# A change to a kernel

A Trainium2 kernel in Tile. Each change is traced through the code before it is run; then its result is given, and at the end why.

## The inputs

From the reference program:

~~~python
D_MODEL = 2048
BATCH = 1
SEQ = 256
DEPTH = 2
GRID_W = 64
N_MIXERS = 2
HEAD_DIM = 128
A_HEADS = 16
A_KV_HEADS = 4
ROPE_THETA = 10000.0
A_Q_BLOCK = 128
A_QKV_WIDTH = (A_HEADS + 2 * A_KV_HEADS) * HEAD_DIM
B_GROUPS = ((128, 1), (512, 4), (2048, 16))
B_HEADS_PER_GROUP = 8
B_Q_BLOCK = 64
B_WIDTH = len(B_GROUPS) * B_HEADS_PER_GROUP * HEAD_DIM
B_QKV_WIDTH = 3 * B_WIDTH
REL_BUCKETS = 32
REL_MAX_DISTANCE = 1024
D_FF = 5632
CONV_WIDTH = 3
EPS = 1e-6
NEG_INF = -1e30
N_A_LAYERS = (DEPTH + 1) // 2
N_B_LAYERS = DEPTH // 2
kernel_name = "hybrid_axial_gqa_dilated_convffn_encoder"
_drawn_inputs = setup_inputs
def setup_inputs(seed: int = 0) -> dict:
    key = jax.random.key(seed)
    ks = jax.random.split(key, 16)
    f32 = jnp.float32
    nrm = lambda k, shape, sc: jax.random.normal(k, shape, f32) * sc
    return {
        "x": jax.random.normal(ks[0], (BATCH, SEQ, D_MODEL), f32),
        "a_w_qkv": nrm(ks[1], (N_A_LAYERS, D_MODEL, A_QKV_WIDTH), D_MODEL ** -0.5),
        "a_w_o": nrm(ks[2], (N_A_LAYERS, A_HEADS * HEAD_DIM, D_MODEL), (A_HEADS * HEAD_DIM) ** -0.5),
        "a_q_gain": 1.0 + nrm(ks[3], (N_A_LAYERS, HEAD_DIM), 0.02),
        "a_k_gain": 1.0 + nrm(ks[4], (N_A_LAYERS, HEAD_DIM), 0.02),
        "b_w_qkv": nrm(ks[5], (N_B_LAYERS, D_MODEL, B_QKV_WIDTH), D_MODEL ** -0.5),
        "b_w_o": nrm(ks[6], (N_B_LAYERS, B_WIDTH, D_MODEL), B_WIDTH ** -0.5),
        "rel_bias": nrm(ks[7], (REL_BUCKETS, len(B_GROUPS) * B_HEADS_PER_GROUP), 0.5),
        "mix_norm": 1.0 + nrm(ks[8], (DEPTH, D_MODEL), 0.02),
        "ffn_norm": 1.0 + nrm(ks[9], (DEPTH, D_MODEL), 0.02),
        "w_up": nrm(ks[10], (DEPTH, D_MODEL, 2 * D_FF), D_MODEL ** -0.5),
        "conv_w": nrm(ks[11], (DEPTH, CONV_WIDTH, 2 * D_FF), CONV_WIDTH ** -0.5),
        "conv_b": nrm(ks[12], (DEPTH, 2 * D_FF), 0.01),
        "w_down": nrm(ks[13], (DEPTH, D_FF, D_MODEL), D_FF ** -0.5),
        "final_norm": 1.0 + nrm(ks[14], (D_MODEL,), 0.02),
    }
def setup_inputs(seed=0):
    import zlib
    import numpy as np
    out = dict(_drawn_inputs(seed))
    spreads = {}
    factors = {'a_q_gain': 8.0,
     'a_k_gain': 8.0,
     'mix_norm': 8.0,
     'conv_b': 5.507,
     'final_norm': 21.625,
     'ffn_norm': 4.929,
     'rel_bias': 3.565}
    for name, (base, spread) in spreads.items():
        noise = np.random.default_rng([zlib.crc32(name.encode()), seed]).standard_normal(out[name].shape)
        drawn = base * np.exp(spread * noise) if base else spread * noise
        out[name] = __import__('jax').numpy.asarray(drawn.astype(out[name].dtype))
    for name, factor in factors.items():
        out[name] = (out[name] * factor).astype(out[name].dtype)
    return out
~~~

## The kernel

This version passes the check below.

~~~python
from contextlib import ExitStack
import concourse.bass as bass
import concourse.tile as tile
from concourse import mybir
from concourse._compat import with_exitstack
F32 = mybir.dt.float32
F32R = mybir.dt.float32r
AF = mybir.ActivationFunctionType
ALU = mybir.AluOpType
AX = mybir.AxisListType
P = 128
D = 2048
NT = 256
NKT = D // P
EPS = 1e-6
NPAIR = 11
HALVES = ((0, 6), (6, 11))
SCALE = 128.0 ** -0.5
NRAW, NHL = 3, 3
AHEAD = 30
NWARM = 11
@with_exitstack
def tile_encoder(ctx: ExitStack, tc: tile.TileContext, x, xT, w_a, w_ao, q_gain, k_gain, w_b, w_bo,
                 rel_bias, gains, w_up, conv, w_down, final_norm, rope, ident_c, onehot, out):
    nc = tc.nc
    PS = bass.MemoryType.PSUM
    cpool = ctx.enter_context(tc.tile_pool(name="cpool", bufs=1))
    hpool = ctx.enter_context(tc.tile_pool(name="hpool", bufs=1))
    spool = ctx.enter_context(tc.tile_pool(name="spool", bufs=1))
    small = ctx.enter_context(tc.tile_pool(name="small", bufs=2))
    accp = ctx.enter_context(tc.tile_pool(name="accp", bufs=4, space=PS))
    psp = ctx.enter_context(tc.tile_pool(name="psp", bufs=4, space=PS))
    dpool = ctx.enter_context(tc.tile_pool(name="dpool", bufs=1, space=bass.MemoryType.DRAM))
    ident = cpool.tile([P, P], F32, name="ident")
    gain = cpool.tile([P, 4, NKT], F32, name="gain")
    nhalf = cpool.tile([P, 8], F32, name="nhalf")
    act0 = cpool.tile([P, 8], F32, name="act0")
    nc.gpsimd.memset(nhalf, -0.5)
    nc.scalar.dma_start(gain, gains)
    nc.scalar.activation(act0, nhalf, AF.Copy)
    nc.gpsimd.dma_start(ident, ident_c)
    h = hpool.tile([P, 2, D], F32, name="h")
    uid = [0]
    def nm(s):
        uid[0] += 1
        return f"{s}_{uid[0]}"
    def ps_tile():
        return psp.tile([P, 512], F32, tag="ps", name=nm("ps"))
    turn = [0]
    def copy(o, i):
        turn[0] ^= 1
        if turn[0]:
            nc.scalar.activation(o, i, AF.Copy)
        else:
            nc.vector.tensor_copy(o, i)
    pending = []
    def start(gen):
        if next(gen, StopIteration) is not StopIteration:
            pending.append(gen)
    def step():
        while pending:
            if next(pending[0], StopIteration) is not StopIteration:
                return
            pending.pop(0)
    def drain():
        while pending:
            step()
    def feed(accs, lhs, kg, wap, first, last, by_m=False, pieces=1, mid=None):
        raw = spool.tile([P, 4, 512], F32, tag="raw", name=nm("raw"), bufs=NRAW)
        rawf, w = raw.rearrange("p a c -> p (a c)"), 2048 // pieces
        for i in range(pieces):
            nc.sync.dma_start(rawf[:, i * w:(i + 1) * w], wap[:, i * w:(i + 1) * w])
            if mid is not None:
                mid(i)
        def mms(order):
            for m, kt in order:
                (wh, wl), j = hls[kt // 2], kt % 2
                xh, xl = lhs[4 * kg + kt]
                st, sp = first and kt == 0, last and kt == 3
                c = slice(m * P, (m + 1) * P)
                nc.tensor.matmul(accs[m], xh[:, c], wh[:, j, :], start=st, stop=False)
                nc.tensor.matmul(accs[m], xh[:, c], wl[:, j, :], start=False, stop=False)
                nc.tensor.matmul(accs[m], xl[:, c], wh[:, j, :], start=False, stop=sp)
        hls = []
        for s in range(2):
            wh = spool.tile([P, 2, 512], F32R, tag="wh", name=nm("wh"), bufs=NHL)
            wl = spool.tile([P, 2, 512], F32R, tag="wl", name=nm("wl"), bufs=NHL)
            r = raw[:, 2 * s:2 * s + 2, :]
            with tc.high_priority(offset=AHEAD):
                for i in range(max(pieces // 2, 1)):
                    c = slice(i, i + 1) if pieces == 4 else slice(0, 2)
                    nc.scalar.activation(wh[:, c], r[:, c], AF.Copy)
                    nc.vector.tensor_tensor(wl[:, c], r[:, c], wh[:, c].bitcast(F32), ALU.subtract)
            hls.append((wh, wl))
            if not by_m:
                mms([(m, kt) for kt in (2 * s, 2 * s + 1) for m in range(2)])
                step()
        if by_m:
            mms([(m, kt) for m in range(2) for kt in range(4)])
    def new_acc():
        return [accp.tile([P, 512], F32, tag="acc", name=nm("acc")) for _ in range(2)]
    def project(w, n, lhs, kgs, by_m=False):
        accs = new_acc()
        for i, kg in enumerate(kgs):
            end = i == len(kgs) - 1
            feed(accs, lhs, kg, w[n, kg], i == 0, end, by_m and end)
        return accs
    def project2(w, n0, n1, lhs, kgs, late, first_done, hook=None):
        a0, a1 = new_acc(), new_acc()
        early = len(kgs) - late
        for k, part in enumerate((range(early), range(early, len(kgs)))):
            if k == 1:
                drain()
            for accs, n in ((a0, n0), (a1, n1)):
                for i in part:
                    kg = kgs[i]
                    mid = hook and hook(n == n0, kg)
                    feed(accs, lhs, kg, w[n, kg], i == 0, i == len(kgs) - 1,
                         pieces=4 if hook and i < 2 else 2 if hook else 1, mid=mid)
                if k == 1 and n == n0:
                    first_done(a0)
        return a1
    def split(hi, lo, src):
        if lo is None:
            copy(hi, src)
            return
        nc.scalar.activation(hi, src, AF.Copy)
        nc.vector.tensor_tensor(lo, src, hi.bitcast(F32), ALU.subtract)
    def split_scaled(hi, lo, src, sc):
        nc.scalar.activation(hi, src, AF.Copy, scale=sc)
        if lo is None:
            return
        nc.vector.scalar_tensor_tensor(lo, src, sc, hi.bitcast(F32), ALU.mult, ALU.subtract)
    def mm3(o, lhsT, rhs, ls, rs, start, stop):
        (lh, ll), (rh, rl) = lhsT, rhs
        if ll is None:
            nc.tensor.matmul(o, lh[ls], rh[rs], start=start, stop=stop)
            return
        nc.tensor.matmul(o, lh[ls], rh[rs], start=start, stop=False)
        nc.tensor.matmul(o, lh[ls], rl[rs], start=False, stop=False)
        nc.tensor.matmul(o, ll[ls], rh[rs], start=False, stop=stop)
    def pair_tile(pool, shape, tag, bufs=1, whole=False):
        if whole:
            return pool.tile(shape, F32, tag=tag + "h", name=nm(tag), bufs=bufs), None
        return tuple(pool.tile(shape, F32R, tag=tag + c, name=nm(tag + c), bufs=bufs) for c in "hl")
    def new_slot(kt):
        return (hpool.tile([P, NT], F32R, tag=f"ah{kt}", name=nm("ah")),
                hpool.tile([P, NT], F32R, tag=f"al{kt}", name=nm("al")))
    def new_slots(kts):
        return {kt: new_slot(kt) for kt in kts}
    def sumsq_cols(ss, n, junk):
        for m in range(2):
            nc.scalar.activation(junk(), h[:, m, n * 512:(n + 1) * 512], AF.Square,
                                 accum_out=ss[:, m, n:n + 1])
    def transpose_cols(hT, n, g):
        for kp in range(2):
            if kp:
                yield
            t = ps_tile()
            for j in range(2):
                kt = 4 * n + 2 * kp + j
                for m in range(2):
                    nc.tensor.transpose(t[:, j * NT + m * P:j * NT + (m + 1) * P],
                                        h[:, m, kt * P:(kt + 1) * P], ident)
            for j in range(2):
                kt = 4 * n + 2 * kp + j
                hi = hpool.tile([P, NT], F32R, tag=f"xh{kt}", name=nm("xh"))
                lo = hpool.tile([P, NT], F32R, tag=f"xl{kt}", name=nm("xl"))
                split_scaled(hi, lo, t[:, j * NT:(j + 1) * NT], gain[:, g, kt:kt + 1])
                hT[kt] = (hi, lo)
    def late_transpose(hT, n, g):
        for _ in range(2):
            yield
        yield from transpose_cols(hT, n, g)
    def rsqrt_mean(dst, ss, n):
        w = ss.shape[-1]
        ms = small.tile([P, w], F32, tag="ms", name=nm("ms"))
        nc.vector.tensor_scalar(ms, ss, 1.0 / n, EPS, op0=ALU.mult, op1=ALU.add)
        nc.gpsimd.tensor_tensor(dst, ms, nhalf[:, :w], ALU.pow)
    warm = spool.tile([P, 2, 512], F32R, tag="wl", name="warm", bufs=NHL)
    nc.vector.memset(warm[:, 0, :].bitcast(F32), 0.0)
    wps = ps_tile()
    for _ in range(NWARM):
        nc.tensor.matmul(wps, warm[:, 0, :P], warm[:, 0, :], start=True, stop=True)
    def finish_rstd(ss):
        tot = small.tile([P, 2], F32, tag="tot", name=nm("tot"))
        nc.vector.tensor_reduce(tot, ss, axis=AX.X, op=ALU.add)
        rstd = small.tile([P, 2], F32, tag="rstd", name=nm("rstd"))
        rsqrt_mean(rstd, tot, D)
        return rstd
    def add_residual(accs, n):
        for m in range(2):
            hs = h[:, m, n * 512:(n + 1) * 512]
            nc.vector.tensor_tensor(hs, accs[m], hs, ALU.add)
    def new_ss():
        return small.tile([P, 2, 4], F32, tag="ss", name=nm("ss"))
    def junk_of(pool):
        return lambda: pool.tile([P, 512], F32, tag="junk", name=nm("junk"))
    def ffn(l, hT, ss_in, g_next, last, side=None):
        with tc.tile_pool(name=nm("fpool"), bufs=1) as fp:
            junk = junk_of(fp)
            shifted = fp.tile([P, 2, 512], F32, name=nm("shifted"))
            nc.gpsimd.memset(shifted, 0.0)
            rstd = finish_rstd(ss_in)
            part = small.tile([P, 2], F32, tag="part", name=nm("part"), bufs=1)
            hTn, ss = {}, new_ss()
            if last:
                fin = fp.tile([P, D], F32, name="fin")
                nc.gpsimd.dma_start(fin, final_norm.partition_broadcast(P))
            blocks = [b for p in range(NPAIR) for b in (p, NPAIR + p)]
            rows, taps = [], []
            def load_row():
                if blocks:
                    rows.append(fp.tile([1, 4 * 512], F32, tag="row", name=nm("row")))
                    nc.gpsimd.dma_start(rows[0], conv[l, blocks.pop(0)])
            def load_taps():
                if rows:
                    taps.append(fp.tile([P, 4, 512], F32, tag="taps", name=nm("taps")))
                    nc.gpsimd.partition_broadcast(taps[0].rearrange("p a c -> p (a c)"), rows.pop())
                    load_row()
            load_row()
            load_taps()
            def up_post(accs, cg=None, after=None):
                u = fp.tile([P, 2, 512], F32, tag="u", name=nm("u"), bufs=2)
                for m in range(2):
                    nc.scalar.activation(u[:, m, :], accs[m], AF.Copy, scale=rstd[:, m:m + 1])
                yield
                nc.sync.dma_start(shifted[1:P, 0, :], u[0:P - 1, 1, :])
                nc.sync.dma_start(shifted[0:P - 1, 1, :], u[1:P, 0, :])
                w = taps.pop()
                cv = cg if cg is not None else fp.tile([P, 2, 512], F32, tag="cv", name=nm("cv"))
                b = fp.tile([P, 2, 512], F32, tag="b", name=nm("b"))
                c = fp.tile([P, 2, 512], F32, tag="c", name=nm("c"))
                nc.gpsimd.tensor_tensor(b, u, w[:, 0:2, :], ALU.mult)
                nc.gpsimd.tensor_tensor(b, b, w[:, 3:4, :].to_broadcast([P, 2, 512]), ALU.add)
                nc.vector.tensor_tensor(cv, u, w[:, 2:3, :].to_broadcast([P, 2, 512]), ALU.mult)
                yield
                yield
                nc.vector.tensor_tensor(c, shifted, w[:, 0:2, :], ALU.mult)
                load_taps()
                nc.vector.tensor_tensor(cv, cv, c, ALU.add)
                yield
                for m in range(2):
                    nc.vector.tensor_tensor(cv[:, m, :], cv[:, m, :], b[:, 1 - m, :], ALU.add)
                if cg is not None:
                    nc.scalar.activation(cv, cv, AF.Silu)
                if after is not None:
                    yield from after(cv)
            def glu(cg, cv, slots, k0):
                yield
                nc.vector.tensor_tensor(cg, cg, cv, ALU.mult)
                yield
                for cp in range(2):
                    yield
                    t = ps_tile()
                    for j in range(2):
                        for m in range(2):
                            c = 2 * cp + j
                            nc.tensor.transpose(t[:, j * NT + m * P:j * NT + (m + 1) * P],
                                                cg[:, m, c * P:(c + 1) * P], ident)
                    for j in range(2):
                        split(*slots[k0 + 2 * cp + j], t[:, j * NT:(j + 1) * NT])
            kgs = list(range(4))
            for hf, (p0, p1) in enumerate(HALVES):
                slots = {}
                for p in range(p0, p1):
                    slots.update(new_slots(range(4 * (p - p0), 4 * (p - p0) + 4)))
                    cg = fp.tile([P, 2, 512], F32, tag="cg", name=nm("cg"), bufs=2)
                    def after(cv, cg=cg, slots=slots, k0=4 * (p - p0)):
                        return glu(cg, cv, slots, k0)
                    if p == 0:
                        va = project2(w_up[l], p, NPAIR + p, hT, kgs, 1,
                                      lambda a, cg=cg: start(up_post(a, cg)))
                    else:
                        ga = project(w_up[l], p, hT, kgs)
                        start(up_post(ga, cg))
                        va = project(w_up[l], NPAIR + p, hT, kgs)
                    start(up_post(va, None, after))
                    if p == 1 and side is not None:
                        start(side())
                def done(accs, n):
                    if hf == 1 and last:
                        for m in range(2):
                            cols = slice(n * 512, (n + 1) * 512)
                            hs = h[:, m, cols]
                            nc.vector.tensor_tensor(hs, accs[m], hs, ALU.add)
                            if n < 3:
                                nc.scalar.activation(junk(), hs, AF.Square, accum_out=ss[:, m, n:n + 1])
                                nc.gpsimd.tensor_tensor(hs, hs, fin[:, cols], ALU.mult)
                            else:
                                nc.vector.scalar_tensor_tensor(junk(), hs, 1.0, hs, ALU.mult, ALU.mult,
                                                               accum_out=ss[:, m, n:n + 1])
                                finish(m)
                        if n == 2:
                            nc.vector.tensor_reduce(part, ss[:, :, :3], axis=AX.X, op=ALU.add)
                            nc.vector.tensor_scalar(part, part, 1.0 / D, EPS, op0=ALU.mult, op1=ALU.add)
                        return
                    add_residual(accs, n)
                    if hf == 1:
                        sumsq_cols(ss, n, junk)
                        start(late_transpose(hTn, n, g_next))
                def finish(m):
                    ms = small.tile([P, 1], F32, tag="ms", name=nm("ms"))
                    nc.vector.tensor_scalar(ms, ss[:, m, 3:4], 1.0 / D, part[:, m:m + 1],
                                            op0=ALU.mult, op1=ALU.add)
                    r = small.tile([P, 1], F32, tag="rstd", name=nm("rstd"))
                    nc.gpsimd.tensor_tensor(r, ms, nhalf[:, :1], ALU.pow)
                    for n in (3, 0, 1, 2):
                        hs = h[:, m, n * 512:(n + 1) * 512]
                        if n == 3:
                            nc.vector.scalar_tensor_tensor(hs, hs, r, fin[:, n * 512:(n + 1) * 512],
                                                           ALU.mult, ALU.mult)
                        elif n == 0 or m == 0:
                            nc.scalar.activation(hs, hs, AF.Copy, scale=r)
                        else:
                            nc.vector.tensor_scalar(hs, hs, r, None, op0=ALU.mult)
                        eng = nc.scalar if m == 1 and n % 2 == 0 else nc.sync
                        eng.dma_start(out.rearrange("(p m) c -> m p c", m=2)[m, :, n * 512:(n + 1) * 512], hs)
                np_ = p1 - p0
                wd = w_down[l][:, p0:p1]
                done(project2(wd, 0, 1, slots, list(range(np_)), 1, lambda a: done(a, 0)), 1)
                for n in (2, 3):
                    done(project(wd, n, slots, list(range(np_)), last and hf == 1 and n == 3), n)
        return hTn, ss
    def out_proj(w, slots, kgs, late, g_next, junk):
        hTn, ss = {}, new_ss()
        def done(accs, n):
            add_residual(accs, n)
            sumsq_cols(ss, n, junk)
            start(late_transpose(hTn, n, g_next))
        done(project2(w, 0, 1, slots, kgs, late, lambda a: done(a, 0)), 1)
        for n in (2, 3):
            done(project(w, n, slots, kgs), n)
        return hTn, ss
    def evac_scaled(pool, accs, rstd, bufs=2):
        o = pool.tile([P, 2, 512], F32, tag="stg", name=nm("stg"), bufs=bufs)
        for m in range(2):
            nc.scalar.activation(o[:, m, :], accs[m], AF.Copy, scale=rstd[:, m:m + 1])
        return o
    def evac_split(pool, accs, rstd, whole=False):
        hi, lo = pair_tile(pool, [P, 2, 512], "v", 1, whole)
        for m in range(2):
            split_scaled(hi[:, m, :], lo if lo is None else lo[:, m, :], accs[m], rstd[:, m:m + 1])
        return hi, lo
    def heads_T(o, s):
        for hp in range(2):
            if hp:
                yield
            t = ps_tile()
            for j in range(2):
                for m in range(2):
                    i = 2 * hp + j
                    nc.tensor.transpose(t[:, j * NT + m * P:j * NT + (m + 1) * P],
                                        s[:, m, i * P:(i + 1) * P], ident)
            hi, lo = (v if v is None else v[:, 2 * hp:2 * hp + 2, :].rearrange("p a c -> p (a c)") for v in o)
            split(hi, lo, t)
    def mixer_a():
        with tc.tile_pool(name="apool", bufs=1) as ap:
            junk = junk_of(ap)
            hT, ss_in = {}, new_ss()
            kgs = list(range(4))
            rp = ap.tile([P, 2, 2, P], F32, name="rp")
            gbs = [ap.tile([P, P], F32, name=f"gb{i}") for i in range(2)]
            tabs = {}
            rstd = []
            def tables():
                nc.sync.dma_start(rp, rope)
                for (nme, g), gb in zip((("k", k_gain), ("q", q_gain)), gbs):
                    nc.sync.dma_start(gb, g.partition_broadcast(P))
                    ct = ap.tile([P, 2, P], F32, name="ct_" + nme)
                    st = ap.tile([P, 2, P], F32, name="st_" + nme)
                    gv = gb.rearrange("p (f e c) -> p f e c", f=2, e=2)
                    for m in range(2):
                        nc.gpsimd.tensor_tensor(ct[:, m, :], rp[:, 0, m, :], gb, ALU.mult)
                        so = st[:, m, :].rearrange("p (f e c) -> p f e c", f=2, e=2)
                        si = rp[:, 1, m, :].rearrange("p (f e c) -> p f e c", f=2, e=2)
                        for e in range(2):
                            nc.gpsimd.tensor_tensor(so[:, :, e, :], si[:, :, e, :], gv[:, :, 1 - e, :], ALU.mult)
                    tabs[nme] = (ct, st)
            def load_xT(n):
                xt = ap.tile([P, 4, NT], F32, tag=("qTh", "qTl", "vh", "vl")[n], name=nm("xt"))
                def load(j0, j1):
                    nc.sync.dma_start(xt[:, j0:j1, :], xT[:, 4 * n + j0:4 * n + j1, :])
                def prep(j):
                    kt = 4 * n + j
                    hT[kt] = (hpool.tile([P, NT], F32R, tag=f"xh{kt}", name=nm("xh")),
                              hpool.tile([P, NT], F32R, tag=f"xl{kt}", name=nm("xl")))
                    split_scaled(*hT[kt], xt[:, j, :], gain[:, 0, kt:kt + 1])
                if n > 0:
                    load(0, 4)
                    for j in range(4):
                        prep(j)
                    return None
                load(0, 1)
                def mid(i):
                    if i < 3:
                        load(i + 1, i + 2)
                    prep(i)
                return mid
            def load_x(n):
                nc.sync.dma_start(h[:, :, n * 512:(n + 1) * 512],
                                  x[:, n * 512:(n + 1) * 512].rearrange("(p m) c -> p m c", m=2))
                sumsq_cols(ss_in, n, junk)
            def hook(first_block, kg):
                if first_block and kg < 3:
                    return load_xT(kg)
                elif first_block:
                    load_x(2)
                    load_x(3)
                    rstd.append(finish_rstd(ss_in))
                elif kg == 0:
                    load_xT(3)
                elif kg == 1:
                    load_x(0)
                    tables()
                elif kg == 2:
                    load_x(1)
            def qk_post(accs, which):
                s = evac_scaled(ap, accs, rstd[0], 1)
                ct, st = tabs[which]
                ssq = small.tile([P, 8], F32, tag="ssq", name=nm("ssq"))
                r = small.tile([P, 8], F32, tag="rqk", name=nm("rqk"), bufs=3)
                ro = ap.tile([P, 2, 512], F32, tag="ro", name=nm("ro"))
                t2 = ap.tile([P, 2, 512], F32, tag="t2", name=nm("t2"))
                sq = ap.tile([P, 2, 512], F32, tag="sq", name=nm("sq"))
                for m in range(2):
                    nc.scalar.activation(sq[:, m, :], accs[m], AF.Square, scale=rstd[0][:, m:m + 1])
                rv, sv = (t.rearrange("p m (a c) -> p m a c", a=4) for t in (ro, s))
                nc.vector.tensor_tensor(rv, sv, ct[:, :, None, :].to_broadcast([P, 2, 4, P]), ALU.mult)
                for m in range(2):
                    t5, s5 = (t[:, m, :].rearrange("p (a f e c) -> p a f e c", a=4, f=2, e=2) for t in (t2, s))
                    st5 = st[:, m, :].rearrange("p (f e c) -> p f e c", f=2, e=2)
                    for e in range(2):
                        nc.gpsimd.tensor_tensor(t5[:, :, :, e, :], s5[:, :, :, 1 - e, :],
                                                st5[:, None, :, e, :].to_broadcast([P, 4, 2, 32]), ALU.mult)
                nc.vector.tensor_tensor(ro, ro, t2, ALU.add)
                nc.vector.tensor_reduce(ssq, sq.rearrange("p m (a c) -> p (m a) c", a=4), axis=AX.X, op=ALU.add)
                rsqrt_mean(r, ssq, P)
                return ro, r
            slots = new_slots(range(16))
            kT = pair_tile(ap, [P, 4, NT], "kT")
            def k_gen(accs):
                ro, rk = qk_post(accs, "k")
                for m in range(2):
                    kv = ro[:, m, :].rearrange("p (a c) -> p a c", a=4)
                    nc.vector.tensor_tensor(kv, kv, rk[:, 4 * m:4 * m + 4, None].to_broadcast([P, 4, P]),
                                            ALU.mult)
                yield
                yield
                yield from heads_T(kT, ro)
            va = project2(w_a, 4, 5, hT, kgs, 1, lambda a: start(k_gen(a)), hook)
            v = evac_split(ap, va, rstd[0])
            def attend(g, accs):
                ro, rq = qk_post(accs, "q")
                nc.vector.tensor_scalar(rq, rq, SCALE, None, op0=ALU.mult)
                rqv = rq.rearrange("p (m a) -> p m a", m=2)
                qT = pair_tile(ap, [P, 4, NT], "qT")
                yield
                yield
                yield
                for _ in heads_T(qT, ro):
                    pass
                prs, pTs, ots = {}, {}, {}
                for k in range(6):
                    yield
                    if k < 4:
                        i = k
                        s = ps_tile()
                        for m in range(2):
                            mm3(s[:, m * NT:(m + 1) * NT], qT, kT,
                                (slice(None), i, slice(m * P, (m + 1) * P)), (slice(None), g), True, True)
                        mx = small.tile([P, 2], F32, tag="mx", name=nm("mx"), bufs=3)
                        nc.vector.tensor_reduce(mx, s.rearrange("p (m c) -> p m c", m=2), axis=AX.X,
                                                op=ALU.max, negate=True)
                        nc.vector.tensor_tensor(mx, mx, rqv[:, :, i], ALU.mult)
                        pr = ap.tile([P, 2, NT], F32, tag="pr", name=nm("pr"), bufs=2)
                        l = small.tile([P, 2], F32, tag="l", name=nm("l"), bufs=3)
                        for m in range(2):
                            nc.scalar.activation(pr[:, m, :], s[:, m * NT:(m + 1) * NT], AF.Exp,
                                                 bias=mx[:, m:m + 1], scale=rq[:, 4 * m + i:4 * m + i + 1],
                                                 accum_out=l[:, m:m + 1])
                        nc.vector.reciprocal(l, l)
                        for m in range(2):
                            nc.vector.tensor_scalar(pr[:, m, :], pr[:, m, :], l[:, m:m + 1], None, op0=ALU.mult)
                        prs[i] = pr
                    if 1 <= k < 5:
                        i = k - 1
                        pr = prs.pop(i)
                        t = ps_tile()
                        for m in range(2):
                            for kt in range(2):
                                nc.tensor.transpose(t[:, kt * NT + m * P:kt * NT + (m + 1) * P],
                                                    pr[:, m, kt * P:(kt + 1) * P], ident)
                        pTs[i] = pair_tile(ap, [P, 2 * NT], "pT", 2)
                        split(pTs[i][0], pTs[i][1], t)
                    if k >= 2:
                        i = k - 2
                        pT = pTs.pop(i)
                        if i % 2 == 0:
                            ot = ps_tile()
                        j = i % 2
                        for kt in range(2):
                            mm3(ot[:, j * NT:(j + 1) * NT], v, pT,
                                (slice(None), kt, slice(g * P, (g + 1) * P)),
                                (slice(None), slice(kt * NT, (kt + 1) * NT)), kt == 0, kt == 1)
                        hi, lo = slots[4 * g + i]
                        split(hi, lo, ot[:, j * NT:(j + 1) * NT])
            for g in range(4):
                start(attend(g, project(w_a, g, hT, kgs)))
            return out_proj(w_ao, slots, kgs, 1, 1, junk)
    scr0 = dpool.tile([8, P, 512], F32, name="scr0")
    scr1 = dpool.tile([16, P, 256], F32, name="scr1")
    def bias_lines():
        with tc.tile_pool(name="lpool", bufs=1) as lp:
            oh = lp.tile([P, 1024], F32, name="oh")
            nc.gpsimd.dma_start(oh, onehot)
            rb = lp.tile([P, 24], F32, name="rb")
            nc.gpsimd.memset(rb, 0.0)
            nc.gpsimd.memset(rb[32:33, :], -1e30)
            nc.gpsimd.dma_start(rb[:32, :], rel_bias)
            lh = lp.tile([P, 24, 32], F32, name="lh")
            nc.vector.tensor_copy(lh, rb[:, :, None].to_broadcast([P, 24, 32]))
            for b in range(6):
                for _ in range(4):
                    yield
                c0, w = ((0, 512), (512, 256), (768, 256))[b // 2]
                t = ps_tile()
                nc.tensor.matmul(t[:, :w], lh[:, 4 * b:4 * b + 4, :].rearrange("p a r -> p (a r)"),
                                 oh[:, c0:c0 + w], start=True, stop=True)
                ln = lp.tile([P, 512], F32, tag="ln", name=nm("ln"), bufs=2)
                nc.vector.tensor_copy(ln[:, :w], t[:, :w])
                dst = scr0[4 * b:4 * b + 4] if b < 2 else scr1[4 * (b - 2):4 * (b - 2) + 4]
                for i in range(4):
                    nc.gpsimd.dma_start(dst[:, 32 * i:32 * i + 32, :], ln[:, :w])
    def mixer_b(hT, ss_in):
        with tc.tile_pool(name="bpool", bufs=1) as bp:
            junk = junk_of(bp)
            rstd = finish_rstd(ss_in)
            slots = {}
            kgs = list(range(4))
            bt0 = bp.tile([P, 4, 2, NT], F32, name="bt0")
            btg = [bp.tile([P, 4, P], F32, name=f"btg{g}") for g in range(2)]
            def biases(hf, g):
                if g == 0:
                    for m in range(2):
                        for b in range(2):
                            rho, sig = divmod(255 + b - m, 2)
                            src = bass.AP(tensor=scr0.tensor,
                                          offset=scr0.offset + 4 * hf * P * 512 + sig * 256 + rho,
                                          ap=[[511, P], [P * 512, 4], [1, P]])
                            nc.gpsimd.dma_start(bt0[:, :, m, b * P:(b + 1) * P], src)
                    return [bt0[:, i] for i in range(4)]
                bt = btg[g - 1]
                src = bass.AP(tensor=scr1.tensor,
                              offset=scr1.offset + ((g - 1) * 8 + 4 * hf) * P * 256 + 127,
                              ap=[[255, P], [P * 256, 4], [1, P]])
                nc.gpsimd.dma_start(bt, src)
                return [bt[:, i] for i in range(4)]
            allp = slice(None)
            for hf in range(2):
                nmx = small.tile([P, 3, 8], F32, tag="nmx", name=nm("nmx"))
                lsum = small.tile([P, 3, 8], F32, tag="lsum", name=nm("lsum"))
                nmv = nmx.rearrange("p g (m a) -> p g m a", m=2)
                probs = []
                e = small.tile([P, 3, 8], F32, tag="e", name=nm("e"))
                def k_gen(accs, kT):
                    ks = evac_scaled(bp, accs, rstd)
                    yield
                    yield
                    yield from heads_T(kT, ks)
                def s_gen(g, accs, kT, bts, nmx=nmx, lsum=lsum, nmv=nmv, probs=probs, e=e):
                    qs = evac_scaled(bp, accs, rstd)
                    qT = pair_tile(bp, [P, 4, NT], "qT", 1, g > 0)
                    yield
                    yield
                    yield from heads_T(qT, qs)
                    W = NT if g == 0 else P
                    for i in range(4):
                        yield
                        s = ps_tile()
                        for m in range(2):
                            ks_ = (allp, i) if g == 0 else (allp, i, slice(m * P, (m + 1) * P))
                            mm3(s[:, m * W:(m + 1) * W], qT, kT, (allp, i, slice(m * P, (m + 1) * P)), ks_,
                                True, True)
                        lg = bp.tile([P, 2, NT], F32, tag="lg", name=nm("lg"), bufs=2)
                        lgv = lg[:, :, :W]
                        b = bts[i] if g == 0 else bts[i][:, None, :].to_broadcast([P, 2, P])
                        nc.vector.scalar_tensor_tensor(lgv, s[:, :2 * W].rearrange("p (m c) -> p m c", m=2),
                                                       SCALE, b, ALU.mult, ALU.add)
                        nc.vector.tensor_reduce(nmv[:, g, :, i], lgv, axis=AX.X, op=ALU.max, negate=True)
                        sl = (2 * g + 1) * 4 + i
                        if g == 0:
                            pr = [hpool.tile([P, NT], F32, tag=f"a{c}{sl}", name=nm("pr")) for c in "hl"]
                        else:
                            pt = hpool.tile([P, NT], F32, tag=f"ah{sl}", name=nm("pr"))
                            pr = [pt[:, :P], pt[:, P:]]
                        for m in range(2):
                            c = 4 * m + i
                            nc.scalar.activation(pr[m], lg[:, m, :W], AF.Exp, bias=nmx[:, g, c:c + 1],
                                                 accum_out=lsum[:, g, c:c + 1])
                        probs.append(pr)
                    if g < 2:
                        return
                    mn = small.tile([P, 8], F32, tag="mn", name=nm("mn"))
                    nc.vector.tensor_tensor(mn, nmx[:, 0, :], nmx[:, 1, :], ALU.min)
                    nc.vector.tensor_tensor(mn, mn, nmx[:, 2, :], ALU.min)
                    nc.vector.tensor_tensor(e, mn[:, None, :].to_broadcast([P, 3, 8]), nmx, ALU.subtract)
                    nc.scalar.activation(e, e, AF.Exp)
                    nc.vector.tensor_tensor(lsum, lsum, e, ALU.mult)
                    nc.vector.tensor_tensor(mn, lsum[:, 0, :], lsum[:, 1, :], ALU.add)
                    nc.vector.tensor_tensor(mn, mn, lsum[:, 2, :], ALU.add)
                    nc.vector.reciprocal(mn, mn)
                    nc.vector.tensor_tensor(e, e, mn[:, None, :].to_broadcast([P, 3, 8]), ALU.mult)
                def v_gen(g, accs, hf=hf, probs=probs, e=e):
                    v = evac_split(bp, accs, rstd, g > 0)
                    pTs = {}
                    yield
                    for k in range(5):
                        yield
                        if k < 4:
                            i = k
                            pr = probs[4 * g + i]
                            t = ps_tile()
                            for m in range(2):
                                c = 4 * m + i
                                nc.vector.tensor_scalar(pr[m], pr[m], e[:, g, c:c + 1], None, op0=ALU.mult)
                                for kt in range(2 if g == 0 else 1):
                                    nc.tensor.transpose(t[:, kt * NT + m * P:kt * NT + (m + 1) * P],
                                                        pr[m][:, kt * P:(kt + 1) * P], ident)
                            pT = pTs[i] = pair_tile(bp, [P, 2 * NT], "pT", 2, g > 0)
                            n = 2 * NT if g == 0 else NT
                            split(pT[0][:, :n], pT[1] if pT[1] is None else pT[1][:, :n], t[:, :n])
                        if k >= 1:
                            i = k - 1
                            j = i % 2
                            pT = pTs.pop(i)
                            if j == 0:
                                o = ps_tile()
                            for kt in range(2):
                                vs = (allp, kt, slice(i * P, (i + 1) * P))
                                if g == 0:
                                    mm3(o[:, j * NT:(j + 1) * NT], v, pT, vs,
                                        (allp, slice(kt * NT, (kt + 1) * NT)), kt == 0, kt == 1)
                                else:
                                    mm3(o[:, j * NT + kt * P:j * NT + (kt + 1) * P], v, pT, vs,
                                        (allp, slice(kt * P, (kt + 1) * P)), True, True)
                            sl = (2 * g + hf) * 4 + i
                            slots[sl] = new_slot(sl)
                            hi, lo = slots[sl]
                            split(hi, lo, o[:, j * NT:(j + 1) * NT])
                for g in range(3):
                    bts = biases(hf, g)
                    ka = project(w_b, 6 * g + 2 + hf, hT, kgs)
                    kT = pair_tile(bp, [P, 4, NT], "kT", 1, g > 0)
                    start(k_gen(ka, kT))
                    start(s_gen(g, project(w_b, 6 * g + hf, hT, kgs), kT, bts))
                for g in range(3):
                    start(v_gen(g, project(w_b, 6 * g + 4 + hf, hT, kgs)))
            return out_proj(w_bo, slots, [0, 2, 4, 1, 3, 5], 3, 3, junk)
    hT, ss = mixer_a()
    hT, ss = ffn(0, hT, ss, 2, False, bias_lines)
    hT, ss = mixer_b(hT, ss)
    ffn(1, hT, ss, None, True)
def _bucket(rel):
    import numpy as np
    nb, exact = 16, 8
    n = np.abs(rel)
    nf = np.maximum(n, 1).astype(np.float32)
    big = exact + (np.log(nf / np.float32(exact)) / np.float32(np.log(1024 / exact))
                   * np.float32(nb - exact)).astype(np.int32)
    big = np.minimum(big, nb - 1)
    return np.where(rel > 0, nb, 0) + np.where(n < exact, n, big)
def _constants():
    import numpy as np
    t = np.arange(NT)
    inv = (np.float32(10000.0) ** (-np.arange(32, dtype=np.float32) / np.float32(32))).astype(np.float32)
    rope = np.zeros((P, 2, 2, P), np.float32)
    for half, pos in ((0, t // 64), (1, t % 64)):
        ang = pos.astype(np.float32)[:, None] * inv[None, :]
        c, s = np.cos(ang), np.sin(ang)
        b = 64 * half
        for tab, q1, q2 in ((0, c, c), (1, -s, s)):
            rope[:, tab, :, b:b + 64] = np.concatenate([q1, q2], axis=1).reshape(P, 2, 64)
    oh = np.zeros((P, 1024), np.float32)
    pos = np.arange(512)
    rel = pos - 255
    row = np.where(np.abs(rel) <= 64, _bucket(rel), 32)
    oh[row, (pos % 2) * 256 + pos // 2] = 1.0
    pos = np.arange(255)
    rel = 2 * (pos - 127)
    for c, dil in ((512, 4), (768, 16)):
        oh[np.where(rel % dil == 0, _bucket(rel), 32), c + pos] = 1.0
    return rope, np.eye(P, dtype=np.float32), oh
def _pack(w):
    k, n = w.shape
    return w.reshape(k // 512, 4, P, n // 512, 512).transpose(3, 0, 2, 1, 4).reshape(n // 512, k // 512, P, 2048)
def kernel(**inputs):
    import numpy as np
    import concourse.bacc as _bacc
    import concourse.tile as _tile
    from concourse.bass_utils import run_bass_kernel_spmd as _run
    a = {k: np.asarray(v) for k, v in inputs.items()}
    rope, eye, oh = _constants()
    mn, fn = a["mix_norm"], a["ffn_norm"]
    gains = np.stack([mn[0], fn[0], mn[1], fn[1]]).reshape(4, NKT, P).transpose(2, 0, 1)
    conv = np.concatenate([a["conv_w"], a["conv_b"][:, None, :]], axis=1)
    conv = conv[:, [0, 2, 1, 3]].reshape(2, 4, 2 * NPAIR, 512).transpose(0, 2, 1, 3).reshape(2, 2 * NPAIR, 1, 2048)
    ins = [
        ("x", a["x"].reshape(NT, D)),
        ("xT", a["x"].reshape(P, 2, NKT, P).transpose(3, 2, 1, 0).reshape(P, NKT, NT)),
        ("w_a", _pack(a["a_w_qkv"][0])),
        ("w_ao", _pack(a["a_w_o"][0])),
        ("q_gain", a["a_q_gain"][0]),
        ("k_gain", a["a_k_gain"][0]),
        ("w_b", _pack(a["b_w_qkv"][0])),
        ("w_bo", _pack(a["b_w_o"][0])),
        ("rel_bias", a["rel_bias"]),
        ("gains", gains),
        ("w_up", np.stack([_pack(a["w_up"][l]) for l in range(2)])),
        ("conv", conv),
        ("w_down", np.stack([_pack(a["w_down"][l]) for l in range(2)])),
        ("final_norm", a["final_norm"]),
        ("rope", rope),
        ("ident", eye),
        ("onehot", oh),
    ]
    nc = _bacc.Bacc("TRN2", target_bir_lowering=False, num_devices=1)
    arrays, args = {}, []
    for name, v in ins:
        v = np.ascontiguousarray(v)
        arrays[f"in_{name}_dram"] = v
        args.append(nc.dram_tensor(f"in_{name}_dram", v.shape, mybir.dt.from_np(v.dtype), kind="ExternalInput").ap())
    args.append(nc.dram_tensor("out_0_dram", (NT, D), F32, kind="ExternalOutput").ap())
    with _tile.TileContext(nc) as tc:
        tile_encoder(tc, *args)
    r = _run(nc, [arrays], core_ids=[0])
    return r.results[0]["out_0_dram"].reshape(1, NT, D)
~~~

## The check

Each version is built for the chip and then run in the instruction-level simulator with its race detector on. The run must end, and the outputs must be finite and agree with the reference within bounds. A version can fail by a data race, a semaphore race, a deadlock, NaN or inf, wrong values, a read of memory that it has not written, or a refusal by the build. The simulator fills memory that was never written with NaN and refuses most reads of bytes that still belong to an earlier tile. Tile gives a tile its slot at its first write; tiles of one tag take their slots in the order in which the code first writes them, while other ready work may be reordered; a deadlock over slots is found when the kernel is built.

## Change 1, to the kernel above

~~~diff
--- before.py
+++ after.py
@@ -62,8 +62,8 @@
             if next(pending[0], StopIteration) is not StopIteration:
                 return
             pending.pop(0)
-    def drain():
-        while pending:
+    def drain(keep=0):
+        while len(pending) > keep:
             step()
     def feed(accs, lhs, kg, wap, first, last, by_m=False, pieces=1, mid=None):
         raw = spool.tile([P, 4, 512], F32, tag="raw", name=nm("raw"), bufs=NRAW)
@@ -196,6 +196,10 @@
         return small.tile([P, 2, 4], F32, tag="ss", name=nm("ss"))
     def junk_of(pool):
         return lambda: pool.tile([P, 512], F32, tag="junk", name=nm("junk"))
+    def block_T(o, s, b, g):
+        rows, cols = slice(32 * g, 32 * g + 32), slice(32 * b, 32 * b + 32)
+        nc.vector.transpose(o[cols].rearrange("p a (m t) -> p a m t", m=2)[:, :, :, rows],
+                            s[rows].rearrange("p m (a c) -> p a m c", c=P)[:, :, :, cols])
     def ffn(l, hT, ss_in, g_next, last, side=None):
         with tc.tile_pool(name=nm("fpool"), bufs=1) as fp:
             junk = junk_of(fp)
@@ -249,17 +253,14 @@
             def glu(cg, cv, slots, k0):
                 yield
                 nc.vector.tensor_tensor(cg, cg, cv, ALU.mult)
-                yield
-                for cp in range(2):
+                cT = fp.tile([P, 4, NT], F32, tag="b", name=nm("cT"))
+                for b in range(4):
                     yield
-                    t = ps_tile()
-                    for j in range(2):
-                        for m in range(2):
-                            c = 2 * cp + j
-                            nc.tensor.transpose(t[:, j * NT + m * P:j * NT + (m + 1) * P],
-                                                cg[:, m, c * P:(c + 1) * P], ident)
-                    for j in range(2):
-                        split(*slots[k0 + 2 * cp + j], t[:, j * NT:(j + 1) * NT])
+                    for g in range(4):
+                        block_T(cT, cg, b, g)
+                yield
+                for j in range(4):
+                    split(*slots[k0 + j], cT[:, j, :])
             kgs = list(range(4))
             for hf, (p0, p1) in enumerate(HALVES):
                 slots = {}
@@ -317,6 +318,7 @@
                         eng = nc.scalar if m == 1 and n % 2 == 0 else nc.sync
                         eng.dma_start(out.rearrange("(p m) c -> m p c", m=2)[m, :, n * 512:(n + 1) * 512], hs)
                 np_ = p1 - p0
+                drain(1)
                 wd = w_down[l][:, p0:p1]
                 done(project2(wd, 0, 1, slots, list(range(np_)), 1, lambda a: done(a, 0)), 1)
                 for n in (2, 3):
@@ -521,7 +523,7 @@
             lh = lp.tile([P, 24, 32], F32, name="lh")
             nc.vector.tensor_copy(lh, rb[:, :, None].to_broadcast([P, 24, 32]))
             for b in range(6):
-                for _ in range(4):
+                for _ in range(2):
                     yield
                 c0, w = ((0, 512), (512, 256), (768, 256))[b // 2]
                 t = ps_tile()
~~~

### Trace

1. The hunks in order:
   - `drain(keep=0)`: the loop becomes `while len(pending) > keep`.
   - `block_T(o, s, b, g)`: a new vector transpose from partitions `32g..32g+31` of `s` to partitions `32b..32b+31` of `o`.
   - `glu`: two PSUM tiles of tag `ps`, 16 TensorE transposes and two yields go. In come `cT` `[P,4,256]` F32, tag `b` in `fp`, 16 `block_T` calls, and splits that read SBUF.
   - `ffn`: `drain(1)` stands before the down projection of each half.
   - `bias_lines`: 2 yields per trip instead of 4, so 12 in all instead of 24.

2. `drain`. The existing calls pass nothing, so `len(pending) > 0` equals the old `while pending`. With `keep=1`, each `step()` either advances the head or pops it and advances the following one. Every generator is finite, so the loop ends. If the pop leaves one generator, that one may advance one yield and stay. If `pending` has 0 or 1 entries, nothing happens.

3. `block_T` shapes. `o[cols]` is `[32,4,256]`, and as `p a m t` it is `[32,4,2,128]`. The slice `rows` makes it `[32,4,2,32]`, with steps 256, 128, 1. `s[rows]` is `[32,2,512]`, and as `p a m c` it is `[32,4,2,128]`. The slice `cols` makes it `[32,4,2,32]`, with steps 128, 512, 1. Both sides have three free dims and 256 elements. The partition dim is dim 0 and steps one row on both sides, so no later dim crosses partitions.

4. `block_T` values. Does each innermost run of 32 form one block? The Trainium skill's Vector page says the transpose works on independent 32×32 blocks. For fixed `a`, `m`, the block gives `cT[32b+p, a, 128m+32g+r] = cg[32g+r, m, 128a+32b+p]`.
   - First call, b=0, g=0: `cT[p,a,128m+r] = cg[r,m,128a+p]`.
   - Middle call, b=2, g=1: p=5, r=3, a=1, m=1 gives `cT[69,1,163] = cg[35,1,197]`, and 197 = 128+69.
   - Last call, b=3, g=3: rows and columns 96 to 127.

   The removed code made `t[q, j*NT + m*P + tok]` from `cg[tok, m, c*P+q]`, and with a = c this is the same map.

5. Coverage of `cT`. Sixteen calls, each 32 partitions × 256 elements, give 131072 elements, which equals 128 × 1024. The b values fill the four partition groups. The g values fill columns 32g within both m halves of all four a. Nothing stays unwritten when `cT[:, j, :]` is read.

6. Legality on the engine. Input and output both lie in SBUF in F32, with 32 partitions starting at 0, 32, 64 or 96. There is a single tensor input, so the hazard of two SBUF inputs in different quadrants cannot arise from the transpose itself. The later `tensor_tensor(lo, src, hi.bitcast(F32), ALU.subtract)` now has two SBUF inputs, both starting at partition 0, so they share a quadrant. The skill does not say whether 4-byte elements or three free dims are refused for this transpose; it gives only the condition that both dims divide by 32, which 32 and 256 meet. This remains a residual risk of refusal.

7. Tag `b`, one slot. Is there a cycle between `up_post`'s `b` and `cT`? Both take 4096 bytes per partition. Within a value block, `b` is last read by `nc.vector.tensor_tensor(cv[:, m, :], cv[:, m, :], b[:, 1 - m, :], ALU.add)`, before `yield from after(cv)`. `cT` is first written after that, following `cg * cv`. The next `b` is first written in the second segment of the next `up_post`, and `step` touches only `pending[0]`. `start` runs a new generator only to its first yield, which writes `u` alone. First writes are therefore b(gate), b(value), cT, b(gate), and each waits only for reads that stand earlier in the code. The suspicion closes on `next(pending[0], StopIteration)`.

8. `cg` and `cv` lifetimes. The transposes read `cg`, which has two slots. `cg` is written by the gate generator, which comes earlier in `pending`, and multiplied in place before the first `block_T`. The `cg` of the pair after next is first written long after those reads. `cv` has one slot and is last read by that multiply. Nothing changes for either.

9. Step counts. A value generator has 4 + 6 = 10 yields, one used by `start`. A gate generator has 4, one used by `start`. A projection of four feeds gives 8 steps.
   - Steady pair: the value generator reaches its yield 9 during the next gate projection. Steps 9 and 10 finish it and move the gate generator, which finishes at step 13 of 16. There is no growing backlog.
   - Pair 0: `project2` gives 2 steps after the gate starts. The next 8 steps bring the value generator to yield 8. The following 8 finish it and gate 1.

10. The side generator. It starts after value 1 at p=1 and stops at its own first yield. In p=2's gate projection value 1 reaches yield 9. In p=2's value projection it finishes and the side reaches yield 8. At p=3's gate projection: side 9 to 12, side end with gate 2 at yield 2, then 3, 4, and gate 2 ends with value 2 at yield 2. When gate 3 starts, the readers of gate 2's `u` are already issued, so two `u` slots serve. The queue is tamer than with 24 yields. `lpool` opens at the same place and closes earlier, still inside `fpool`. The `ln` tile keeps two slots, and each trip's PSUM tile is read by its `tensor_copy`.

11. `drain(1)` against the down projection. Could an early feed read `slots` not yet written? In half 0, `np_` = 6 and `late` = 1, so the early part reads kg 0..4, pairs 0..4. After `drain(1)` only value 5 may remain, since it was started last, so pairs 0..4 have issued their splits. kg 5 is read after `drain()` at `k == 1`. In half 1 `np_` = 5: kg 0..3 early, kg 4 late. The dictionary keys exist from `new_slots`, and the writes precede the reads in code.

12. Reuse of the slot tags `ah`/`al` over halves. Half 1's first splits come after all of half 0's down-projection matmuls in the code, because the blocks n = 2, 3 are emitted before `hf` advances. Half 0 leaves no late transposes. In half 1 those start inside `done`, after `drain(1)`, so their order is as before.

13. Removed PSUM work. The `ps` tiles of `glu` disappear with their transposes and readers together, so no release is left waiting. The other `ps` users keep four banks. Space does not grow: `cT` shares the `b` slot at equal size.

14. Weighing. The riskiest new access is the sixteen partial writes of `cT` in a slot shared with `b`, read by four splits. Coverage (step 5) and the one-at-a-time generator order (step 7) close it. The index map equals the old one, and a transpose moves fp32 values without arithmetic. What remains is a possible refusal of the F32 three-dim transpose. The forecast is that the version passes.

Verdict before the run: it passes the check (chance of passing: 83 in 100).

### Result

The version passed the check.

## Why change 1 passed

A near version read memory that it had not written, or went out of bounds:

~~~text
RuntimeError: Attempt to read data for sbuf tensor ah_788_3895 (id: 707) accessed memory that's uninitialized
~~~

From that version to this one:

~~~diff
--- before.py
+++ after.py
@@ -63,6 +63,6 @@
                 return
             pending.pop(0)
-    def drain():
-        while pending:
+    def drain(keep=0):
+        while len(pending) > keep:
             step()
     def feed(accs, lhs, kg, wap, first, last, by_m=False, pieces=1, mid=None):
@@ -254,5 +254,4 @@
                 yield
                 nc.vector.tensor_tensor(cg, cg, cv, ALU.mult)
-                yield
                 cT = fp.tile([P, 4, NT], F32, tag="b", name=nm("cT"))
                 for b in range(4):
@@ -260,7 +259,6 @@
                     for g in range(4):
                         block_T(cT, cg, b, g)
+                yield
                 for j in range(4):
-                    if j % 2 == 0:
-                        yield
                     split(*slots[k0 + j], cT[:, j, :])
             kgs = list(range(4))
@@ -321,4 +319,5 @@
                         eng.dma_start(out.rearrange("(p m) c -> m p c", m=2)[m, :, n * 512:(n + 1) * 512], hs)
                 np_ = p1 - p0
+                drain(1)
                 wd = w_down[l][:, p0:p1]
                 done(project2(wd, 0, 1, slots, list(range(np_)), 1, lambda a: done(a, 0)), 1)
@@ -525,5 +524,5 @@
             nc.vector.tensor_copy(lh, rb[:, :, None].to_broadcast([P, 24, 32]))
             for b in range(6):
-                for _ in range(4):
+                for _ in range(2):
                     yield
                 c0, w = ((0, 512), (512, 256), (768, 256))[b // 2]
~~~

The easiest place to break is the down projection. Its matmuls read `slots` that only the queued `glu` generators write, and the rule from the code is that the split must be emitted before the feed that reads it.

In the near version a value generator has 12 yields and `bias_lines` has 24. Counting `step()` calls in half 0 of layer 0, the projections end with gate 4 at yield 3, then value 4, gate 5 and value 5 each at yield 1. The early part reads pair 4 at `kg` 4 of block 0, after 8 steps, when value 4 stands only at yield 8. Its splits follow yields 11 and 12. The number in `ah_788` is the `uid` count of `nm`, and counting the `nm` calls of the near version in code order gives 788 to the first `ah` tile of pair 4, the one the first matmul of that feed reads.

Here the counts are 10 and 12, so by the same count only value 5 is pending before `wd`. `drain(1)` therefore finds nothing to do, but it guarantees that pairs 0 to 4 are emitted. Pair 5 is read after `drain()` at `k == 1`. Either the shorter generators or `drain(1)` alone would cover this read by the count; neither alone was run.

On a chip. No chip run of this version is shown, and a pass in the simulator leaves that open.

The trace in hindsight. The forecast was right. Step 11 decided it: only the last value generator may remain, and its pair is read after `drain()`. Steps 9 and 10 recount correctly and show the queue already that short, though the trace did not conclude that `drain(1)` does nothing here. Step 1 miscounts what leaves `glu`: the removed loops make 2 × 2 × 2 = 8 TensorE transposes per call, not 16, and the yields of `glu` rise from 4 to 6, where the step names only two that go. Step 9 uses the right 6, so nothing later rests on the slip. Step 6 rested on the skill's silence about a 4-byte transpose with three free dims; the pass settles that for the build and simulator only. The pass also agrees with the index map of step 4 and the `b` slot order of step 7. Step 14 ranked the `cT` writes as riskiest, whereas the near version failed on the `slots` read.

To carry over. When a change adds or removes yields in generators that are advanced by a fixed number of `step()` calls, recount the backlog at the first read of their results, side generators included, and look for a drain that bounds it.
